# A change to a kernel

A Trainium2 kernel in Tile for eight cores. Each change is traced through the code before it is run; then its result is given, and at the end why.

## The inputs

From the reference program:

~~~python
D_MODEL = 2048
BATCH = 1
SEQ = 512
DEPTH = 1
HEAD_DIM = 64
A_HEADS = 8
A_WIDTH = A_HEADS * HEAD_DIM
DILATED_PAIRS = ((128, 1), (512, 4), (2048, 16))
B_WIDTH = 512
CONV_WIDTH = 31
C_Q_HEADS = 16
C_KV_HEADS = 2
C_WIDTH = C_Q_HEADS * HEAD_DIM
C_WINDOW = 128
MIX_WIDTH = A_WIDTH + B_WIDTH + C_WIDTH
IN_WIDTHS = (A_WIDTH, A_WIDTH, A_WIDTH,
             B_WIDTH, B_WIDTH,
             C_WIDTH, C_KV_HEADS * HEAD_DIM, C_KV_HEADS * HEAD_DIM)
IN_WIDTH = sum(IN_WIDTHS)
D_FF = -(-(8 * D_MODEL) // (3 * 256)) * 256
BLOCK = 128
EPS = 1e-6
kernel_name = "hybrid_dilated_conformer_swa_sink_block"
_drawn_inputs = setup_float32
def setup_float32(seed: int = 0) -> dict:
    key = jax.random.key(0)
    ks = jax.random.split(key, 17)
    f32 = jnp.float32
    nrm = lambda k, shp: jax.random.normal(k, shp, dtype=f32)
    return {
        "x": nrm(ks[0], (BATCH, SEQ, D_MODEL)),
        "norm1_g": 1.0 + 0.02 * nrm(ks[1], (DEPTH, D_MODEL)),
        "w_in": nrm(ks[2], (DEPTH, D_MODEL, IN_WIDTH)) * D_MODEL ** -0.5,
        "a_q_g": 1.0 + 0.02 * nrm(ks[3], (DEPTH, HEAD_DIM)),
        "a_k_g": 1.0 + 0.02 * nrm(ks[4], (DEPTH, HEAD_DIM)),
        "conv_w": nrm(ks[5], (DEPTH, CONV_WIDTH, B_WIDTH)) * CONV_WIDTH ** -0.5,
        "conv_b": 0.02 * nrm(ks[6], (DEPTH, B_WIDTH)),
        "conv_ln_g": 1.0 + 0.02 * nrm(ks[7], (DEPTH, B_WIDTH)),
        "conv_ln_b": 0.02 * nrm(ks[8], (DEPTH, B_WIDTH)),
        "c_q_g": 1.0 + 0.02 * nrm(ks[9], (DEPTH, HEAD_DIM)),
        "c_k_g": 1.0 + 0.02 * nrm(ks[10], (DEPTH, HEAD_DIM)),
        "c_sinks": 0.5 * nrm(ks[11], (DEPTH, C_Q_HEADS)),
        "w_out": nrm(ks[12], (DEPTH, MIX_WIDTH, D_MODEL)) * MIX_WIDTH ** -0.5,
        "norm2_g": 1.0 + 0.02 * nrm(ks[13], (DEPTH, D_MODEL)),
        "w_gate": nrm(ks[14], (DEPTH, D_MODEL, D_FF)) * D_MODEL ** -0.5,
        "w_up": nrm(ks[15], (DEPTH, D_MODEL, D_FF)) * D_MODEL ** -0.5,
        "w_down": nrm(ks[16], (DEPTH, D_FF, D_MODEL)) * D_FF ** -0.5,
    }
def setup_float32(seed=0):
    import zlib
    import numpy as np
    out = dict(_drawn_inputs(seed))
    spreads = {}
    factors = {'norm1_g': 6.191,
     'a_q_g': 8.0,
     'a_k_g': 8.0,
     'conv_b': 17.287,
     'conv_ln_g': 35.366,
     'conv_ln_b': 36.42,
     'c_q_g': 8.0,
     'c_k_g': 8.0,
     'c_sinks': 200.0,
     'norm2_g': 12.438}
    for name, (base, spread) in spreads.items():
        noise = np.random.default_rng([zlib.crc32(name.encode()), seed]).standard_normal(out[name].shape)
        drawn = base * np.exp(spread * noise) if base else spread * noise
        out[name] = __import__('jax').numpy.asarray(drawn.astype(out[name].dtype))
    for name, factor in factors.items():
        out[name] = (out[name] * factor).astype(out[name].dtype)
    return out
def setup_inputs():
    return {k: jnp.asarray(v).astype(jnp.bfloat16) for k, v in setup_float32(0).items()}
~~~

## The kernel

This version passes the check below.

~~~python
import contextlib
import numpy as np
import ml_dtypes
import concourse.bass as bass
from concourse import mybir
BF = mybir.dt.bfloat16
F32 = mybir.dt.float32
FR = mybir.dt.float32r
A = mybir.AluOpType
AF = mybir.ActivationFunctionType
AX = mybir.AxisListType
EPS = 1e-6
NEG = -1e30
GROUP = [list(range(8))]
ALL = ("core_a", "core_b", "hbm")
def input_shard_spec():
    return {
        "x": (None, ALL, None),
        "conv_w": (None, None, ALL),
        "conv_b": (None, ALL),
        "conv_ln_g": (None, ALL),
        "conv_ln_b": (None, ALL),
        "c_sinks": (None, ALL),
        "w_out": (None, None, ALL),
        "norm2_g": (None, ALL),
        "w_gate": (None, None, ALL),
        "w_up": (None, None, ALL),
        "w_down": (None, None, ALL),
    }
def _tables():
    i = np.arange(128)[:, None]
    j = np.arange(128)[None, :]
    ident = (i == j).astype(np.float32)
    ident2 = (i % 64 == np.arange(64)[None, :]).astype(np.float32)
    blk = (i // 64 == j // 64).astype(np.float32) / 64.0
    def mult(dist):
        m = ((dist >= 0) & (dist <= 128)).astype(np.float32)
        m += ((dist >= 0) & (dist % 4 == 0))
        m += ((dist >= 0) & (dist % 16 == 0))
        return m
    mC = [np.where((128 * d + i - j >= 0) & (128 * d + i - j <= 127), 0.0, NEG) for d in (1, 0)]
    ms = [mult(128 * d + i - j) for d in (3, 2, 1, 0)]
    ln = [np.where(m > 0, np.log(np.maximum(m, 1)), NEG).astype(np.float32) for m in ms]
    hi = [m.astype(ml_dtypes.bfloat16).astype(np.float32) for m in ln]
    lo = [np.where(m > 0, a - b, 0.0) for m, a, b in zip(ms, ln, hi)]
    t1 = np.concatenate([ident, ident2, blk], 1)
    t2 = np.concatenate(mC, 1)
    t3 = np.concatenate(hi, 1).astype(np.float32) + np.concatenate(lo, 1).astype(ml_dtypes.bfloat16).astype(np.float32)
    return t1.astype(ml_dtypes.bfloat16), t2.astype(ml_dtypes.bfloat16), t3.astype(np.float32)
def kernel(tc, ins, outs):
    nc = tc.nc
    V, S, G, T = nc.vector, nc.scalar, nc.gpsimd, nc.tensor
    out = outs[0]
    t1np, t2np, t3np = _tables()
    t1d = nc.inline_tensor(t1np, name="tab1")
    t2d = nc.inline_tensor(t2np, name="tab2")
    t3d = nc.inline_tensor(t3np, name="tab3")
    dep_info = mybir.DependencyInfo(mybir.DependencyClass.Sync, mybir.DependencyReason.DATA)
    def after(a, b):
        tc.add_manual_dep(a.ins, b.ins.name, dep_info)
    cst = tc.sbuf_pool(name="cst", bufs=1)
    main = tc.sbuf_pool(name="main", bufs=1)
    wk = tc.sbuf_pool(name="wk", bufs=2)
    stack, stack0 = contextlib.ExitStack(), contextlib.ExitStack()
    psp = tc.psum_pool(name="psp", bufs=8)
    with cst as cp, main as mp, wk as wp, psp as pp:
        def bank():
            return pp.tile([128, 512], F32, name="bank", tag="bank")
        def bankb():
            return pp.tile([128, 1024], BF, name="bankb", tag="bank")
        t1 = cp.tile([128, 320], BF, name="t1")
        ident, ident2, blk = t1[:, 0:128], t1[:, 128:192], t1[:, 192:320]
        identr = cp.tile([128, 128], FR, name="identr")
        ones = cp.tile([128, 128], BF, name="ones")
        onesr = cp.tile([128, 128], FR, name="onesr")
        onesm = cp.tile([8, 64], F32, name="onesm")
        g1 = cp.tile([128, 16], F32, name="g1")
        vec = cp.tile([128, 8], F32, name="vec")
        ckg = cp.tile([128, 64], BF, name="ckg")
        sink = cp.tile([128, 2], BF, name="sink")
        qs = cp.tile([128, 2], F32, name="qs")
        skf = cp.tile([128, 2], F32, name="skf")
        nsk = cp.tile([128, 2], F32, name="nsk")
        wo = mp.tile([128, 2, 8, 256], BF, name="wo")
        wgu = mp.tile([128, 16, 1408], BF, name="wgu")
        mixAB = [mp.tile([128, 256], BF, name=f"mixAB{h}") for h in range(2)]
        mixC = [mp.tile([128, 256], BF, name=f"mixC{h}") for h in range(2)]
        gAB = [mp.tile([128, 8, 256], BF, name=f"gAB{h}") for h in range(2)]
        gC = [mp.tile([128, 8, 256], BF, name=f"gC{h}") for h in range(2)]
        x1 = mp.tile([128, 2, 512], BF, name="x1")
        x1g = [mp.tile([128, 2, 256], BF, name=f"x1g{h}") for h in range(2)]
        gX = [mp.tile([128, 8, 512], BF, name=f"gX{h}") for h in range(2)]
        st1 = [mp.tile([1, 512], F32, name="st1")] * 2
        gst1 = [mp.tile([8, 512], F32, name=f"gst1{h}") for h in range(2)]
        st2 = [mp.tile([1, 256], FR, name=f"st2{h}") for h in range(2)]
        gst2 = [mp.tile([8, 256], FR, name=f"gst2{h}") for h in range(2)]
        RB = [mp.tile([128, 256], F32, name=f"RB{h}") for h in range(2)]
        gA = [[mp.tile([128, 8, 256], BF, name=f"gA0{i}") for i in range(5)], []]
        gL = [mp.tile([128, 4, 256], BF, name="gL0"), None]
        cur = [None, 0]
        def bcast(dst, src, pattern="R p f -> S p R f", sizes=None):
            cc = cur[0]
            s = cc.sems[cur[1]]
            cur[1] += 1
            if pattern == "p s c":
                inc = cc.remote_dma_broadcast_einops(dst, src, remote_sem=s, rearrange="R p S c -> S p R c")
            else:
                inc = cc.remote_dma_broadcast_einops(dst, src, remote_sem=s, repeat=pattern, sizes=sizes)
            cc.wait_inc(s, inc, acquire=[dst])
        def sigmoid2(t):
            S.activation(t, t, AF.Exp, scale=-1.0)
            S.activation(t, t, AF.Ln, bias=1.0)
            S.activation(t, t, AF.Exp, scale=-1.0)
        def sigmoid(dst, src, tmp):
            V.tensor_scalar(tmp, src, -43.0, None, A.max)
            sigmoid2(tmp)
        def fill(g, n):
            r = None
            for _ in range(n):
                r = next(g, None)
            return r
        def drain(g):
            r = None
            for v in g:
                r = v
            return r
        hooks = {}
        def gate_up(hf):
            gx = gX[hf][:].rearrange("p r (m c) -> p (r m) c", m=2)
            def finish(i, pg):
                pgv = pg[:].rearrange("p (t c) -> p t c", t=2)
                np_ = 128 if i < 5 else 64
                gu = wp.tile([128, 2, 256], BF, name="gu")
                if i < 5:
                    V.tensor_tensor(gu[:], pgv, RB[hf][:].unsqueeze(1).to_broadcast([128, 2, 256]), A.mult)
                else:
                    V.tensor_tensor(gu[0:64, 0, :], pg[0:64, 0:256], RB[hf][0:64, :], A.mult)
                    V.tensor_tensor(gu[0:64, 1, :], pg[64:128, 0:256], RB[hf][64:128, :], A.mult)
                sg = wp.tile([128, 256], F32, name="sg", tag="sg")
                sgv = sg[0:np_, :]
                sigmoid(sgv, gu[0:np_, 0, :], sgv)
                yield
                yield
                yield
                yield
                yield
                at = wp.tile([128, 256], BF, name="at")
                V.tensor_tensor(gu[0:np_, 0, :], gu[0:np_, 0, :], gu[0:np_, 1, :], A.mult)
                done = V.tensor_tensor(at[0:np_, :], gu[0:np_, 0, :], sgv, A.mult)
                if i < 5:
                    bcast(gA[hf][i][:], at[:])
                else:
                    bcast(gL[hf][:], at[0:64, :], "R (q a) f -> S (R q) a f", {"a": 4})
                for f in hooks.get((hf, i), ()):
                    after(f, done)
            fin = iter(())
            for i in range(6):
                pg = bank()
                n = 0
                for t in range(2 if i < 5 else 1):
                    c0 = t * 768 + i * 128 if i < 5 else 640
                    for k in range(16):
                        mm = T.matmul(pg[:, t * 256:(t + 1) * 256], wgu[:, k, c0:c0 + 128], gx[:, k, :], start=k == 0, stop=k == 15)
                        n += 1
                        if n % 2 == 0:
                            next(fin, None)
                        yield mm
                drain(fin)
                fin = finish(i, pg)
            drain(fin)
            yield
        early = stack0.enter_context(tc.sbuf_pool(name="early", bufs=1))
        ep = early
        xs = ep.tile([64, 8, 256], BF, name="xs")
        hT = [ep.tile([128, 8, 4, 64], BF, name=f"hT{c}") for c in range(4)]
        kall = ep.tile([64, 8, 128], FR, name="kall")
        vall = ep.tile([128, 8, 64], BF, name="vall")
        coll = tc.collective(
            replica_groups=GROUP,
            shared_outs=[t[:] for t in hT + [xs, kall, vall] + gAB + gC + gst1 + gX + gst2 + gA[0] + [gL[0]]],
            sems=25,
        )
        with coll as cc:
            cur[:] = [cc, 0]
            w = ep.tile([128, 16, 576], BF, name="w")
            mskC = ep.tile([128, 256], BF, name="mskC")
            mskA = ep.tile([128, 512], FR, name="mskA")
            w2 = ep.tile([128, 16], F32, name="w2")
            Wd = ep.tile([128, 16, 64], BF, name="Wd")
            hp = ep.tile([128, 544], BF, name="hp")
            ss = ep.tile([128, 2], F32, name="ss")
            RS = ep.tile([128, 64], F32, name="RS")
            id2f = ep.tile([128, 64], F32, name="id2f")
            epsT = ep.tile([128, 1], F32, name="epsT")
            qA = ep.tile([64, 512], FR, name="qA")
            kA = ep.tile([64, 512], FR, name="kA")
            qC = ep.tile([64, 2, 512], FR, name="qC")
            vA = ep.tile([128, 4, 64], BF, name="vA")
            wflat = wgu[:].rearrange("p k c -> p (k c)")
            xo = wflat[:, 0:1024]
            x2 = wflat[0:64, 1024:3072].rearrange("p (s c) -> p s c", s=8)
            junk = wflat[:, 3072:4096]
            hO = [wflat[:, 4096 + c * 256:4352 + c * 256] for c in range(4)]
            hg = wflat[:, 5120:5632].bitcast(F32)
            g1s, stg, cw = wflat[0:16, 6144:6272], wflat[0:32, 6272:6400], wflat[0:32, 6400:6464]
            stack.enter_context(tc.manual_schedule(engines={mybir.EngineType.PE, mybir.EngineType.SP, mybir.EngineType.Pool}))
            xv = ins["x"][0]
            def load_x(q, h):
                q.dma_start(out=xo[h * 64:h * 64 + 64, :].rearrange("p (c f) -> p c f", c=4),
                            in_=xv.rearrange("r (c h f) -> h r c f", h=2, f=256)[h])
            nc.sync.dma_start(out=g1s, in_=ins["norm1_g"][0].rearrange("(k p) -> k p", p=128))
            load_x(nc.sync, 0)
            S.dma_start(out=t1[:], in_=t1d[:, :])
            load_x(S, 1)
            G.memset(stg, 0.0)
            G.memset(cw, 0.0)
            S.preload_act_table_set("natural_log_exp_and_others")
            V.memset(ones[:], 1.0)
            V.tensor_copy(onesr[:], ones[:])
            V.memset(onesm[:], 1.0 / 512)
            V.memset(epsT[:], EPS)
            V.memset(hp[:], 0.0)
            pid = nc.sync.partition_id()
            kv = nc.sync.snap(pid // 4)
            pidT = nc.tensor.partition_id()
            kvT = nc.tensor.snap(pidT // 4)
            quT = nc.tensor.snap(pidT % 4)
            wi = ins["w_in"][0].rearrange("(k p) c -> p k c", p=128)
            def load_w(c0, off, n, k0=0, k1=16):
                return nc.sync.dma_start(out=w[:, k0:k1, c0:c0 + n], in_=wi[:, k0:k1, bass.ds(off, n)])
            def small(q, row, c0, nm):
                q.dma_start(out=stg[row:row + 1, c0:c0 + 64], in_=ins[nm][0:1, :])
            G.dma_start(out=cw[0:31, :], in_=ins["conv_w"][0])
            G.dma_start(out=sink[:], in_=ins["c_sinks"][0:1, :].to_broadcast([128, 2]))
            G.dma_start(out=stg[0:2, :], in_=ins["norm2_g"][0].rearrange("(k p) -> k p", p=128))
            small(G, 4, 0, "conv_b")
            small(G, 5, 0, "conv_ln_g")
            small(G, 6, 0, "conv_ln_b")
            def load_ug(k0):
                return [load_w(0, 1536 + pid * 64, 64, k0, k0 + 8), load_w(64, 2048 + pid * 64, 64, k0, k0 + 8)]
            def load_pc(k0):
                return [load_w(128, 2560 + pid * 128, 128, k0, k0 + 8)]
            gw = [[], [], [], []]
            load_ug(0)
            load_pc(0)
            small(nc.sync, 3, 0, "c_q_g")
            small(nc.sync, 3, 64, "c_q_g")
            small(nc.sync, 2, 0, "a_q_g")
            small(nc.sync, 2, 64, "a_k_g")
            small(nc.sync, 7, 0, "c_k_g")
            gw[1] += load_ug(8)
            gw[2] += load_pc(8)
            for k0 in (0, 8):
                gw[3].append(load_w(448, pid * 64, 64, k0, k0 + 8))
                gw[3].append(load_w(512, 512 + pid * 64, 64, k0, k0 + 8))
            load_w(320, 3584 + kv * 64, 64)
            load_w(384, 3712 + kv * 64, 64)
            nc.sync.dma_start(out=mskA[:].bitcast(F32), in_=t3d[:, :])
            nc.sync.dma_start(out=mskC[:], in_=t2d[:, :])
            load_w(256, 1024 + pid * 64, 64)
            nc.sync.dma_start(out=x2, in_=xv.rearrange("r (s c) -> r s c", s=8))
            def hk(k, r0, n):
                c, h, j = k // 4, (k // 2) % 2, k % 2
                return hT[c][:, bass.ds(r0, n) if not isinstance(r0, int) else slice(r0, r0 + n), j * 2 + h, :]
            def pr8(ap):
                return ap.rearrange("p (r f) -> p r f", f=64)
            with tc.manual_schedule(engines={mybir.EngineType.DVE, mybir.EngineType.Activation}):
                warm = bank()
                def warm_up(n):
                    for _ in range(n):
                        T.matmul(warm[:], ones[:], hp[:, 0:512], start=True, stop=True)
                warm_up(6)
                pb = bankb()
                for c in range(8):
                    T.transpose(pb[:, c * 128:(c + 1) * 128], xo[:, c * 128:(c + 1) * 128], ident)
                V.tensor_copy(id2f[:], ident2)
                S.activation(junk[:, 0:512], xo[:, 0:512], AF.Square, accum_out=ss[:, 0:1])
                V.scalar_tensor_tensor(junk[:, 512:1024], xo[:, 512:1024], 1.0, xo[:, 512:1024], A.mult, A.mult, accum_out=ss[:, 1:2])
                pv = bankb()
                sb = bank()
                T.transpose(pv[:, 0:16], g1s, ident[0:16, 0:16])
                V.tensor_copy(g1[:], pv[:, 0:16])
                for i in range(2):
                    T.matmul(sb[:, 0:64], ss[:, i:i + 1].to_broadcast([128, 128]), id2f[:], start=i == 0, stop=i == 1)
                for i in range(4):
                    k = (i % 2) * 2 + i // 2
                    S.activation(hg[:, i * 64:i * 64 + 64], pb[:, i * 64:i * 64 + 64], AF.Copy, scale=g1[:, k:k + 1])
                S.activation(RS[:], sb[:, 0:64], AF.Ln, scale=1.0 / 2048, bias=epsT[:])
                S.activation(RS[:], RS[:], AF.Exp, scale=-0.5)
                for c in range(4):
                    if c == 0:
                        d = V.tensor_tensor(hO[0].rearrange("p (q f) -> p q f", q=4), hg.rearrange("p (q f) -> p q f", q=4),
                                            RS[:].unsqueeze(1).to_broadcast([128, 4, 64]), A.mult)
                    else:
                        for j in range(2):
                            for h in range(2):
                                o = ((c * 2 + j) * 2 + h) * 64
                                k = c * 4 + h * 2 + j
                                d = V.scalar_tensor_tensor(hO[c][:, (j * 2 + h) * 64:(j * 2 + h) * 64 + 64], pb[:, o:o + 64], g1[:, k:k + 1], RS[:], A.mult, A.mult)
                    bcast(hT[c][:].rearrange("p r k f -> p r (k f)"), hO[c][:])
                    for f in gw[c]:
                        after(f, d)
                warm_up(12)
                ug, psC = bank(), bank()
                tp_ = bankb()
                for c, ps, c0 in ((0, ug, 0), (0, psC, 128), (1, ug, 0), (1, psC, 128), (2, ug, 0), (3, ug, 0), (2, psC, 128), (3, psC, 128)):
                    for k in range(c * 4, c * 4 + 4):
                        T.matmul(pr8(ps[:]), w[:, k, c0:c0 + 128], hk(k, 0, 8), start=k == 0, stop=k == 15)
                    if c == 1 and c0 == 0:
                        T.transpose(tp_[0:64, 32:64], cw, ident[0:32, 0:32])
                        T.transpose(tp_[:, 0:32], stg, ident[0:32, 0:32])
                V.tensor_scalar(w2[0:64, :], tp_[0:64, 32:64:2], 1.0, None, A.mult)
                V.tensor_scalar(w2[64:128, :], tp_[0:64, 33:64:2], 1.0, None, A.mult)
                G.tensor_tensor(Wd[:], ident2.unsqueeze(1).to_broadcast([128, 16, 64]),
                                w2[:].unsqueeze(2).to_broadcast([128, 16, 64]), A.mult)
                V.tensor_copy(vec[:], tp_[:, 0:8])
                V.tensor_scalar(qs[:], vec[:, 2:4], 0.125, None, A.mult)
                V.tensor_copy(identr[:], ident)
                V.tensor_copy(skf[:], sink[:])
                V.tensor_scalar(nsk[:], sink[:], -1.0, None, A.mult)
                wa = stack.enter_context(tc.sbuf_pool(name="wa", bufs=2, reuse_waits="tile"))
                def gate(h):
                    c = slice(h * 256, h * 256 + 256)
                    th = wa.tile([64, 256], F32, name="th", tag="t64")
                    sigmoid(th[:], ug[64:128, c], th[:])
                    V.tensor_tensor(hp[0:64, 30 + h * 256:30 + h * 256 + 256], th[:], ug[0:64, c], A.mult)
                    a, b = (0, 286) if h == 0 else (285, 543)
                    V.tensor_copy(hp[64:128, a:b], hp[0:64, a + 1:b + 1])
                gate(0)
            if True:
                wgv = ins["w_gate"][0].rearrange("(k p) c -> p k c", p=128)
                wuv = ins["w_up"][0].rearrange("(k p) c -> p k c", p=128)
                wov = ins["w_out"][0]
                gu2 = [(wo[:, 1, k8, :], wov[1024:2048, :].rearrange("(r p) c -> p r c", p=128)[:, k8, :]) for k8 in (slice(0, 4), slice(4, 8))]
                gu2 += [(wo[h:h + 64, 0, :, :], wov[h * 8:h * 8 + 512, :].rearrange("(r p) c -> p r c", p=64)) for h in (0, 64)]
                def piece(k0, k1, c0, c1, v, o):
                    gu2.append((wgu[:, k0:k1, c0:c1], v[:, k0:k1, c0 - o:c1 - o]))
                for v, c0, o in ((wgv, 0, 0), (wuv, 768, 768)):
                    for k0 in (0, 8):
                        piece(k0, k0 + 8, c0, c0 + 256, v, o)
                for v, c0, c1, o in ((wgv, 256, 704, 0), (wuv, 1024, 1408, 768)):
                    for k0 in (0, 4, 8, 12):
                        piece(k0, k0 + 4, c0, c1, v, o)
                gu2.append((wgu[:, :, 704:768], wuv[:, :, 640:704]))
                def paced(inst, n=1):
                    for _ in range(n):
                        if gu2:
                            o, i_ = gu2.pop(0)
                            after(nc.sync.dma_start(out=o, in_=i_), inst)
                def proj(c0, r0):
                    ps = bank()
                    for k in range(16):
                        yield T.matmul(pr8(ps[:, 0:256]), w[:, k, c0:c0 + 128], hk(k, r0, 4), start=k == 0, stop=k == 15)
                    yield ps
                def ckv():
                    ps = bank()
                    for k in range(16):
                        yield T.matmul(pr8(ps[:, 0:128]), w[:, k, 320:448], hk(k, quT * 2, 2), start=k == 0, stop=k == 15)
                    yield ps
                def va():
                    pr = bank()
                    for rb in range(4):
                        for k in range(16):
                            for e in range(2):
                                mm = T.matmul(pr[e * 64:e * 64 + 64, rb * 64:rb * 64 + 64], hT[k // 4][:, rb * 2 + e, (k % 2) * 2 + (k // 2) % 2, :], w[:, k, 256:320], start=k == 0, stop=k == 15)
                            yield mm
                    yield pr
                def conv(h):
                    yp = bank()
                    for i in range(16):
                        e = (i % 2) * 64
                        yield T.matmul(yp[e:e + 64, 0:256], Wd[:, i, :], hp[:, h * 256 + 2 * i:h * 256 + 2 * i + 256], start=i < 2, stop=i > 13)
                    yield yp
                def sq_of(ps, n):
                    sq = wa.tile([128, n], BF, name=f"sq{n}")
                    S.activation(sq[:], ps[:, 0:n], AF.Square)
                    return sq
                def norm_stat(sq, n, b):
                    mp_ = bank()
                    q = b.shape[0]
                    T.matmul(mp_[0:q, 0:n], b, sq[0:q, 0:n], start=True, stop=True)
                    r = wa.tile([128, n], F32, name=f"qr{n}", tag="f1k", bufs=3)
                    S.activation(r[0:q, :], mp_[0:q, 0:n], AF.Ln, bias=epsT[0:q, :])
                    S.activation(r[0:q, :], r[0:q, :], AF.Exp, scale=-0.5)
                    return r
                def qC_norm(h, r):
                    c = slice(h * 256, h * 256 + 256)
                    for e in range(2):
                        hs = slice(e * 64, e * 64 + 64)
                        V.scalar_tensor_tensor(qC[:, e, c], psC[hs, c], qs[hs, 1:2], r[hs, :], A.mult, A.mult)
                def qkA_norm(h, ps, r):
                    c = slice(h * 256, h * 256 + 256)
                    V.scalar_tensor_tensor(qA[:, c], ps[0:64, 0:256], qs[0:64, 0:1], r[0:64, :], A.mult, A.mult)
                    V.scalar_tensor_tensor(kA[:, c], ps[64:128, 0:256], vec[64:128, 2:3], r[64:128, :], A.mult, A.mult)
                def ck_sq(pk):
                    sqk = wa.tile([64, 128], BF, name="sqk", bufs=1)
                    S.activation(sqk[:], pk[0:64, 0:128], AF.Square)
                    cvs = wa.tile([128, 128], BF, name="cvs", bufs=1)
                    V.tensor_copy(cvs[64:128, :], pk[64:128, 0:128])
                    return sqk, cvs
                def ck_send(pk, sqk, cvs):
                    r = norm_stat(sqk, 128, blk[0:64, 0:64])
                    ckn = wa.tile([64, 128], FR, name="ckn", bufs=1)
                    V.scalar_tensor_tensor(ckn[:], pk[0:64, 0:128], vec[0:64, 7:8], r[0:64, :], A.mult, A.mult)
                    bcast(kall[:], ckn[:])
                    tv = bankb()
                    T.transpose(tv[:, 0:64], cvs[64:128, :], ident[64:128, 64:128])
                    cvn = wa.tile([128, 64], BF, name="cvn", bufs=1)
                    S.copy(cvn[:], tv[:, 0:64])
                    bcast(vall[:], cvn[:])
                ys = {}
                def conv_stat(h, yp):
                    y = wa.tile([64, 256], BF, name="y")
                    ysq = wa.tile([64, 256], BF, name="ysq", bufs=1)
                    yo = wa.tile([64, 256], F32, name="yo", tag="t64")
                    S.activation(yo[:], yp[64:128, 0:256], AF.Identity, bias=vec[0:64, 4:5])
                    V.tensor_tensor(y[:], yp[0:64, 0:256], yo[:], A.add)
                    V.tensor_tensor(ysq[:], y[:], y[:], A.mult)
                    ys[h] = y, ysq
                def conv_send(h):
                    sp = bank()
                    for j, t in enumerate(ys[h]):
                        T.matmul(sp[0:1, j * 256:(j + 1) * 256], ones[0:64, 0:1], t[:], start=True, stop=True)
                    S.copy(st1[h][:], sp[0:1, :])
                    bcast(gst1[h][:], st1[h][:], "R p f -> S (R p) f")
                ln = {}
                def ln_a(h):
                    mu = bank()
                    T.matmul(mu[0:64, 0:256], onesm[:], gst1[h][:, 0:256], start=True, stop=True)
                    T.matmul(mu[64:128, 0:256], onesm[:], gst1[h][:, 256:512], start=True, stop=True)
                    e2 = wa.tile([128, 256], F32, name="e2", tag="f1k", bufs=3)
                    hi = slice(64, 128)
                    msq = wa.tile([64, 256], F32, name="msq", tag="t64")
                    var = wa.tile([64, 256], F32, name="var", tag="t64")
                    S.activation(e2[hi, :], mu[0:64, 0:256], AF.Square)
                    V.tensor_tensor(e2[hi, :], mu[hi, 0:256], e2[hi, :], A.subtract)
                    V.tensor_scalar(e2[hi, :], e2[hi, :], 0.0, EPS, A.max, A.add)
                    S.activation(e2[hi, :], e2[hi, :], AF.Ln)
                    S.activation(var[:], e2[hi, :], AF.Exp, scale=-0.5)
                    V.tensor_tensor(msq[:], ys[h][0][:], mu[0:64, 0:256], A.subtract)
                    V.scalar_tensor_tensor(msq[:], msq[:], vec[0:64, 5:6], var[:], A.mult, A.mult)
                    V.tensor_scalar(var[:], msq[:], vec[0:64, 6:7], -43.0, A.add, A.max)
                    sigmoid2(var[:])
                    V.scalar_tensor_tensor(mixAB[h][64:128, :], msq[:], vec[0:64, 6:7], var[:], A.add, A.mult)
                def ln_send(h):
                    bcast(gAB[h][64:128, :, :], mixAB[h][64:128, :])
                class Unit:
                    def __init__(self, qb, dil):
                        self.qb, self.dil = qb, dil
                        self.H = 1 if dil else 2
                        self.k0 = 0 if dil else max(qb - 1, 0)
                        self.nk = (qb + 1 - self.k0) * 128
                    def scores(self):
                        qb, nk, k0 = self.qb, self.nk, self.k0
                        self.sp = sp = bank()
                        if self.dil:
                            T.matmul(sp[:, 0:nk], identr[:], mskA[:, 512 - nk:512], start=True, stop=False)
                            T.matmul(sp[:, 0:nk], qA[:, qb * 128:(qb + 1) * 128], kA[:, 0:nk], start=False, stop=True)
                            return
                        for h in range(2):
                            T.matmul(sp[:, h * nk:(h + 1) * nk], ident, mskC[:, 256 - nk:256], start=h == 0, stop=False, skip_group_check=True)
                        for h in range(2):
                            T.matmul(sp[:, h * nk:(h + 1) * nk], qC[:, h, qb * 128:(qb + 1) * 128], kall[:].rearrange("p r f -> p (r f)")[:, bass.ds(kvT * 512 + k0 * 128, nk)],
                                     start=False, stop=h == 1, skip_group_check=True)
                    def exps(self):
                        H, nk, tag = self.H, self.nk, "CA"[self.dil]
                        spv = self.sp[:, 0:H * nk].rearrange("p (h c) -> p h c", h=H)
                        negM = wa.tile([128, H], F32, name="negM" + tag)
                        V.tensor_reduce(negM[:], spv, AX.X, A.max, negate=True)
                        if not self.dil:
                            V.tensor_tensor(negM[:], negM[:], nsk[:], A.min)
                            self.es = es = wa.tile([128, H], F32, name="es")
                            V.tensor_tensor(es[:], negM[:], skf[:], A.add)
                        self.P = wa.tile([128, H, 512 // H], BF, name="P" + tag, tag="P", bufs=3)
                        self.den = wa.tile([128, H], F32, name="den" + tag)
                        for h in range(H):
                            S.activation(self.P[:, h, 0:nk], spv[:, h, :], AF.Exp, bias=negM[:, h:h + 1], accum_out=self.den[:, h:h + 1])
                        if not self.dil:
                            S.activation(es[:], es[:], AF.Exp)
                    def diag(self):
                        H, den = self.H, self.den
                        if not self.dil:
                            V.tensor_tensor(den[:], den[:], self.es[:], A.add)
                        V.reciprocal(den[:], den[:])
                        self.dg = wa.tile([128, H, 128], BF, name="dg" + "CA"[self.dil])
                        for h in range(H):
                            V.tensor_scalar(self.dg[:, h, :], ident, den[:, h:h + 1], None, A.mult)
                    def turn(self):
                        H, nkb = self.H, self.nk // 128
                        tp = bank()
                        for kb in range(nkb):
                            for h in range(H):
                                o = (kb * H + h) * 128
                                T.matmul(tp[:, o:o + 128], self.P[:, h, kb * 128:(kb + 1) * 128], self.dg[:, h, :], start=True, stop=True)
                        self.pT = wa.tile([128, 512], BF, name="pT" + "CA"[self.dil], tag="pT", bufs=3)
                        n = nkb * H * 128
                        if self.dil:
                            V.tensor_copy(self.pT[:, 0:n], tp[:, 0:n])
                        else:
                            S.copy(self.pT[:, 0:n], tp[:, 0:n])
                    def values(self, op):
                        n, H, nkb = self.H * 128, self.H, self.nk // 128
                        c = (self.qb % 2) * n
                        for kb in range(nkb):
                            T.matmul(op[0:64, c:c + n], vA[:, kb, :] if self.dil else vall[:].rearrange("p r f -> p (r f)")[:, bass.ds(kvT * 256 + (self.k0 + kb) * 64, 64)], self.pT[:, kb * n:kb * n + n], start=kb == 0, stop=kb == nkb - 1)
                def outC(hf, op):
                    opv = op[0:64, :].rearrange("p (b h c) -> p h b c", b=2, h=2)
                    for h in range(2):
                        V.tensor_copy(mixC[hf][h * 64:h * 64 + 64, :].rearrange("p (b c) -> p b c", b=2), opv[:, h])
                    bcast(gC[hf][:], mixC[hf][:])
                def outA(hf, op):
                    V.tensor_copy(mixAB[hf][0:64, :], op[0:64, 0:256])
                    bcast(gAB[hf][0:64, :, :], mixAB[hf][0:64, :])
                po = {}
                def o_windowed(hf):
                    p = po[hf] = bank()
                    for m in range(2):
                        pm = p[:, m * 256:(m + 1) * 256]
                        for b in range(4):
                            T.matmul(pm[:, b * 64:(b + 1) * 64], xs[:, hf * 4 + b, m * 128:(m + 1) * 128], ident[0:64, 0:64], start=m + b == 0, stop=False, skip_group_check=True)
                    for m in range(2):
                        pm = p[:, m * 256:(m + 1) * 256]
                        for k in range(8):
                            yield T.matmul(pm, wo[:, 1, k, m * 128:(m + 1) * 128], gC[hf][:, k, :], start=False, stop=False, skip_group_check=True)
                def o_rest(hf):
                    for m in range(2):
                        pm = po[hf][:, m * 256:(m + 1) * 256]
                        for k in range(8):
                            yield T.matmul(pm, wo[:, 0, k, m * 128:(m + 1) * 128], gAB[hf][:, k, :], start=False, stop=m == 1 and k == 7, skip_group_check=True)
                def x1_send(hf):
                    pv_ = po[hf][:].rearrange("p (m c) -> p m c", m=2)
                    i_ = V.tensor_tensor(x1g[hf][:], pv_, vec[:, 0:2].unsqueeze(2).to_broadcast([128, 2, 256]), A.mult)
                    bcast(gX[hf][:], x1g[hf][:].rearrange("p m r -> p (m r)"))
                    sq1 = wp.tile([128, 512], BF, name="sq1", bufs=1)
                    S.activation(sq1[:], po[hf][:], AF.Square)
                    S.copy(x1[:, :, hf * 256:hf * 256 + 256], pv_)
                    return sq1
                def x1_stat(hf, sq1):
                    sps = bank()
                    for m in range(2):
                        T.matmul(sps[0:1, 0:256], ones[:, 0:1], sq1[:, m * 256:(m + 1) * 256], start=m == 0, stop=m == 1)
                    V.tensor_copy(st2[hf][:], sps[0:1, 0:256])
                    bcast(gst2[hf][:], st2[hf][:], "R p f -> S (R p) f")
                def rb_tile(hf):
                    rs2 = bank()
                    T.matmul(rs2[:, 0:256], onesr[0:8, :], gst2[hf][:], start=True, stop=True)
                    rt = wp.tile([128, 256], F32, name="rt", tag="sg")
                    V.tensor_scalar(rt[:], rs2[:, 0:256], 1.0 / 2048, EPS, A.mult, A.add)
                    S.activation(rt[:], rt[:], AF.Ln)
                    S.activation(RB[hf][:], rt[:], AF.Exp, scale=-0.5)
                C = [Unit(qb, False) for qb in range(4)]
                D = [Unit(qb, True) for qb in range(4)]
                gck, a0, a1, gva, cv0, cv1 = ckv(), proj(448, 0), proj(448, 4), va(), conv(0), conv(1)
                def urgent():
                    return tc.high_priority()
                sqc = [sq_of(psC[:, h * 256:h * 256 + 256], 256) for h in range(2)]
                paced(fill(a0, 16))
                psA = fill(a0, 1)
                with urgent():
                    sqa = sq_of(psA, 256)
                for h in range(2):
                    qC_norm(h, norm_stat(sqc[h], 256, blk))
                paced(fill(cv0, 16))
                yp = fill(cv0, 1)
                with urgent():
                    conv_stat(0, yp)
                gate(1)
                paced(fill(gck, 16))
                pk = fill(gck, 1)
                with urgent():
                    sqk, cvs = ck_sq(pk)
                paced(fill(a1, 6))
                with urgent():
                    qkA_norm(0, psA, norm_stat(sqa, 256, blk))
                    conv_send(0)
                    ck_send(pk, sqk, cvs)
                bcast(xs[:], x2, "p s c")
                paced(fill(a1, 10))
                psA1 = fill(a1, 1)
                sqa1 = sq_of(psA1, 256)
                with urgent():
                    D[0].scores()
                    D[1].scores()
                    D[0].exps()
                    D[1].exps()
                paced(fill(gva, 16))
                qkA_norm(1, psA1, norm_stat(sqa1, 256, blk))
                paced(fill(gva, 16))
                with urgent():
                    C[0].scores()
                    C[1].scores()
                    C[0].exps()
                    C[1].exps()
                    D[0].diag()
                    D[1].diag()
                paced(fill(gva, 32))
                pva = fill(gva, 1)
                with urgent():
                    D[0].turn()
                    D[1].turn()
                    V.tensor_copy(vA[:], pva[:, 0:256].rearrange("p (b c) -> p b c", b=4))
                    C[0].diag()
                    C[1].diag()
                    ln_a(0)
                op = bank()
                paced(fill(cv1, 8))
                with urgent():
                    D[0].values(op)
                    D[1].values(op)
                    outA(0, op)
                    C[0].turn()
                    C[1].turn()
                paced(fill(cv1, 8))
                yp = fill(cv1, 1)
                conv_stat(1, yp)
                op = bank()
                with urgent():
                    C[0].values(op)
                    C[1].values(op)
                    outC(0, op)
                    ln_send(0)
                C[2].scores()
                C[3].scores()
                C[2].exps()
                C[3].exps()
                oc0 = o_windowed(0)
                D[2].scores()
                paced(fill(oc0, 8))
                conv_send(1)
                C[2].diag()
                C[3].diag()
                C[2].turn()
                paced(fill(oc0, 8))
                C[3].turn()
                D[3].scores()
                with urgent():
                    drain(o_rest(0))
                    sq1 = x1_send(0)
                op = bank()
                C[2].values(op)
                C[3].values(op)
                outC(1, op)
                with urgent():
                    x1_stat(0, sq1)
                D[2].exps()
                D[3].exps()
                ln_a(1)
                D[2].diag()
                D[3].diag()
                ln_send(1)
                D[2].turn()
                D[3].turn()
                op = bank()
                D[2].values(op)
                D[3].values(op)
                outA(1, op)
                gl = gate_up(0)
                paced(fill(gl, 12))
                rb_tile(0)
                paced(fill(gl, 12))
                oc1 = o_windowed(1)
                paced(fill(gl, 12))
                paced(drain(oc1))
                paced(fill(gl, 12))
                drain(o_rest(1))
                with urgent():
                    sq1 = x1_send(1)
                paced(fill(gl, 10))
                with urgent():
                    x1_stat(1, sq1)
                paced(fill(gl, 30), 20)
                rb_tile(1)
                drain(gl)
            stack.close()
        stack0.close()
        with tc.sbuf_pool(name="late", bufs=1, reuse_waits="tile") as lp:
            gA[1] = [lp.tile([128, 8, 256], BF, name=f"gA1{i}") for i in range(5)]
            gL[1] = lp.tile([128, 4, 256], BF, name="gL1")
            gO = [lp.tile([128, 8, 256], BF, name=f"gO{i}") for i in range(4)]
            wd = lp.tile([128, 8, 5, 256], BF, name="wd")
            wdl = lp.tile([128, 4, 256], BF, name="wdl")
            wdv = ins["w_down"][0].rearrange("(r f) c -> r f c", r=8)
            for r in range(8):
                i_ = max(r - 1, 0) // 2
                hooks.setdefault((1, i_), []).extend([
                    nc.sync.dma_start(out=wd[:, r, :, :], in_=wdv[r, 0:640, :].rearrange("(i p) c -> p i c", p=128)),
                    nc.sync.dma_start(out=wdl[r * 16:r * 16 + 16, :, :], in_=wdv[r, 640:704, :].rearrange("(p a) c -> p a c", a=4))])
            coll2 = tc.collective(
                replica_groups=GROUP,
                shared_outs=[t[:] for t in gA[1] + [gL[1]] + gO],
                sems=11,
            )
            with coll2 as cc, tc.manual_schedule(engines={mybir.EngineType.PE, mybir.EngineType.DVE, mybir.EngineType.Activation}):
                cur[:] = [cc, 0]
                drain(gate_up(1))
                for rb in range(4):
                    hf, r0 = rb // 2, (rb % 2) * 128
                    ob = wp.tile([128, 256], BF, name="ob")
                    for c0, nc_ in (((0, 256),) if rb < 3 else ((0, 128), (128, 128))):
                        pd = bank()
                        o = pd[:, 0:nc_]
                        n = 0
                        for i in range(5):
                            for r_ in range(8):
                                T.matmul(o, gA[hf][i][:, r_, r0:r0 + 128], wd[:, r_, i, c0:c0 + nc_], start=n == 0, stop=False)
                                n += 1
                        for m in range(c0 // 128, (c0 + nc_) // 128):
                            T.matmul(pd[:, m * 128 - c0:(m + 1) * 128 - c0], x1[:, m, rb * 128:(rb + 1) * 128], ident, start=False, stop=False)
                        for a in range(4):
                            T.matmul(o, gL[hf][:, a, r0:r0 + 128], wdl[:, a, c0:c0 + nc_], start=False, stop=a == 3)
                        V.tensor_copy(ob[:, c0:c0 + nc_], o)
                        bcast(gO[rb][:, :, c0:c0 + nc_], ob[:, c0:c0 + nc_])
                    nc.sync.dma_start(out=out[0, rb * 128:(rb + 1) * 128, :].rearrange("p (r c) -> p r c", r=8), in_=gO[rb][:])
~~~

## The check

Each version is built for the chip and then run in the instruction-level simulator with its race detector on. The run must end, and the outputs must be finite and agree with the reference within bounds. A version can fail by a data race, a semaphore race, a deadlock, NaN or inf, wrong values, a read of memory that it has not written, or a refusal by the build. The simulator fills memory that was never written with NaN and refuses most reads of bytes that still belong to an earlier tile. Tile gives a tile its slot at its first write; tiles of one tag take their slots in the order in which the code first writes them, while other ready work may be reordered; a deadlock over slots is found when the kernel is built.

## Change 1, to the kernel above

~~~diff
--- before.py
+++ after.py
@@ -554,63 +554,68 @@
                 def urgent():
                     return tc.high_priority()
                 sqc = [sq_of(psC[:, h * 256:h * 256 + 256], 256) for h in range(2)]
-                paced(fill(a0, 16))
+                fill(cv0, 16)
+                yp = fill(cv0, 1)
+                with urgent():
+                    conv_stat(0, yp)
+                fill(a0, 12)
+                with urgent():
+                    conv_send(0)
+                fill(a0, 4)
                 psA = fill(a0, 1)
                 with urgent():
                     sqa = sq_of(psA, 256)
-                for h in range(2):
-                    qC_norm(h, norm_stat(sqc[h], 256, blk))
-                paced(fill(cv0, 16))
-                yp = fill(cv0, 1)
-                with urgent():
-                    conv_stat(0, yp)
-                gate(1)
                 paced(fill(gck, 16))
                 pk = fill(gck, 1)
                 with urgent():
+                    qkA_norm(0, psA, norm_stat(sqa, 256, blk))
                     sqk, cvs = ck_sq(pk)
-                paced(fill(a1, 6))
-                with urgent():
-                    qkA_norm(0, psA, norm_stat(sqa, 256, blk))
-                    conv_send(0)
+                paced(fill(a1, 8))
+                with urgent():
                     ck_send(pk, sqk, cvs)
                 bcast(xs[:], x2, "p s c")
-                paced(fill(a1, 10))
-                psA1 = fill(a1, 1)
-                sqa1 = sq_of(psA1, 256)
+                gate(1)
                 with urgent():
                     D[0].scores()
                     D[1].scores()
                     D[0].exps()
                     D[1].exps()
+                    for h in range(2):
+                        qC_norm(h, norm_stat(sqc[h], 256, blk))
+                paced(fill(a1, 8))
+                psA1 = fill(a1, 1)
+                sqa1 = sq_of(psA1, 256)
                 paced(fill(gva, 16))
-                qkA_norm(1, psA1, norm_stat(sqa1, 256, blk))
+                with urgent():
+                    D[0].diag()
+                    D[1].diag()
                 paced(fill(gva, 16))
                 with urgent():
                     C[0].scores()
                     C[1].scores()
                     C[0].exps()
                     C[1].exps()
-                    D[0].diag()
-                    D[1].diag()
-                paced(fill(gva, 32))
-                pva = fill(gva, 1)
+                    ln_a(0)
+                fill(gva, 16)
                 with urgent():
                     D[0].turn()
                     D[1].turn()
+                paced(fill(gva, 16))
+                pva = fill(gva, 1)
+                with urgent():
                     V.tensor_copy(vA[:], pva[:, 0:256].rearrange("p (b c) -> p b c", b=4))
                     C[0].diag()
                     C[1].diag()
-                    ln_a(0)
+                qkA_norm(1, psA1, norm_stat(sqa1, 256, blk))
                 op = bank()
-                paced(fill(cv1, 8))
-                with urgent():
+                fill(cv1, 8)
+                with urgent():
+                    C[0].turn()
                     D[0].values(op)
+                    C[1].turn()
                     D[1].values(op)
                     outA(0, op)
-                    C[0].turn()
-                    C[1].turn()
-                paced(fill(cv1, 8))
+                fill(cv1, 8)
                 yp = fill(cv1, 1)
                 conv_stat(1, yp)
                 op = bank()
~~~

### Trace

1. Hunk by hunk. There is one hunk, inside the DVE/Activation-reorderable section.
 - `fill(cv0, 16)`, `conv_stat(0, yp)` and `conv_send(0)` move ahead of or into `a0`. They touch `bank`, `t64`, `y`, `ysq`, `st1`, `gst1`.
 - Two early `paced` calls and the two `cv1` ones lose their weight loads (`gu2`, `wo`, `wgu`).
 - `qkA_norm(0, ...)` moves before `ck_sq`. It touches `f1k`, `bank`, `qA`, `kA`.
 - The loop `qC_norm(h, norm_stat(sqc[h], 256, blk))` moves from just after `sqa` to after `D[1].exps()`. It touches `sq256`, `f1k`, `bank`, `psC`, `qC`.
 - `gate(1)` moves after `bcast(xs...)`. It touches `ug`, `hp`, `t64`.
 - `a1` splits 8/8, and `gva` splits 16/16/16/16.
 - `D.diag`, `D.turn` and `ln_a(0)` shift. `qkA_norm(1)` moves after the `vA` copy.
 - `C.turn` interleaves with `D.values`.

2. Generator counts. `proj` yields 16 matmuls and then the bank: `a0` takes 12+4+1, `a1` takes 8+8+1. `va` yields 4·16=64 and then `pr`: 16·4+1. `conv` yields 16 and then `yp`: 16+1, and 8+8+1 for `cv1`. Each variable receives a bank, not a matmul.

3. Are the weights still loaded before their reads, with fewer paced calls? `gu2` holds 2+2 pieces for `wo`, then 4+8+1 for `wgu`, 17 in all. New calls before `oc0`: gck, a1, a1, gva, gva, gva, six pops, indices 0–5. All four `wo` pieces (0–3) are therefore written before `o_windowed(0)`. The two `oc0` calls make eight pops, which covers wgu 0:256 and 768:1024. `gl` matmuls 0–63 (i=0,1) read only these.
 The later pops come after 12, 24 and 36 gl matmuls, at the `oc1` drain, and after 48 and 58: fourteen, indices 0–13. `fill(gl, 30)` then issues matmuls 58–87. Matmuls 64–79 read 256:384 (indices 8–11). Matmuls 80–87 read 1024:1152 for k=0..7, which are indices 12 and 13. The last trip fits exactly, and `20` pops the other three before k=8 is read.

4. Does a weight load overwrite staging in `wflat` too early? `x2` sits at flat columns 1024–3072. The first piece over it is index 4, popped at the fifth paced call, and `bcast(xs[:], x2, "p s c")` is emitted after the second. The write follows the read in the code, so dependency tracking orders them.

5. `gate(1)` and `conv(0)`. `conv(0)` reads `hp` columns up to 285. `gate(1)` writes 286 onward in the lower half and 285 onward in the upper half. The upper column 285 meets only tap 31, whose `cw` row was memset to zero. `cv0` stands before `gate(1)` in both versions, so nothing changes in value.

6. Tag `t64` (2 slots). The first-write order is th0, yo0, th1, var, msq, yo1. `gate(1)` still precedes `ln_a(0)`, and `conv_stat(1)` follows it. th1 takes th0's slot, which needs only `gate(0)` finished. This ring turns freely.

7. Tag `sq256`. The allocation is `sq = wa.tile([128, n], BF, name=f"sq{n}")`, with no `bufs`, in a pool with `bufs=2`. All callers pass n=256. The writes in code order are:
 - `sqc = [sq_of(psC[:, h * 256:h * 256 + 256], 256) for h in range(2)]`, two tiles, filling slots 0 and 1;
 - `sqa = sq_of(psA, 256)`, the third, which needs one of those slots back;
 - `sqa1`, the fourth.
 
 What releases sqc[0]? Its accessors are the ACT square and the matmul in `norm_stat(sqc[0], 256, blk)`. That matmul now comes after `D[1].exps()`. sqc[1]'s matmul comes right behind it.

8. What stands before that matmul on TensorE? The engine is under `tc.manual_schedule(engines={mybir.EngineType.PE, ...})`, entered on `stack` and closed only later, so its order is the code's order. In the changed text that order is cv0, a0(12), the `conv_send(0)` matmuls, a0(4), gck, then `norm_stat(sqa, 256, blk)`, whose matmul reads `sqa`, and only much later `norm_stat(sqc[h], ...)`.
 Could `sqa` be written without a release? Two slots are held by sqc[0] and sqc[1], and neither has had its last read. Could the scheduler write `sqa` before the sqc pair? Tiles of one tag are first written in code order, and the sqc squares stand first. Could `urgent()` help? Priority reorders ready ACT or DVE work; it neither adds a slot nor moves a PE matmul past another.
 The cycle is: the `sqa` square waits for sqc[0]'s slot; the slot waits for the sqc[0] matmul; that matmul waits in program order behind the `sqa` matmul; the `sqa` matmul waits for the `sqa` square.

9. Why the earlier order escaped: there the `qC_norm` loop came directly after `sqa` was coded and before `norm_stat(sqa...)`. PE could read sqc[0] and free its slot, after which `sqa` was written. Only the swap closes the cycle.

10. Remaining places, briefly. `f1k` (3 slots) runs r(sqa), r(sqk), r(C0), r(C1), e2, r(a1); each releases by vector work whose inputs come earlier. D[0] and D[1] read `qA`/`kA` columns 0:256, which `qkA_norm(0)` writes. `bank` has 8 slots, with `ug`, `psC` and later `psA1` among those held longer; all but `warm`, which nothing reads, are evacuated by ACT/DVE, and no second cycle shows. The broadcast order st1, kall, vall, xs is unchanged, so the semaphore indices do not shift.

11. Weighing. The counts, the loads and the semaphores hold. The `sq256` ring closes a cycle on every schedule, since PE order is fixed and the tag has two slots. It would be met while the kernel is being built, before any value is computed. The forecast is a deadlock over slots, first at the third `sq256` tile.

Verdict before the run: it deadlocks (chance of passing: 3 in 100).

### Result

The version deadlocked.

~~~text
concourse.bass_interp.DeadlockException: Deadlock detected!
Tile sq256_392 (needed by I-393, InstActivation from kernel.py::376) is waiting for a slot of tag 'sq256' (without tag= or offset=, a tile's tag is its name) of pool 'wa' (bufs=2); all of that tag's slots are held by sq256_342, sq256_344.
If the tiles on a line above must be live at the same time, raise bufs= for their tag or give some of them another tag.
Core 0, ins I-413, InstMatmult from kernel.py::381 deadlocked waiting for instruction I-393, InstActivation from kernel.py::376 to complete in instruction I-413
Core 0, ins I-415, InstActivation from kernel.py::383 deadlocked waiting for instruction I-413, InstMatmult from kernel.py::381 to complete in instruction I-415
Core 0, ins I-416, InstActivation from kernel.py::384 deadlocked waiting for instruction I-415, InstActivation from kernel.py::383 to complete in instruction I-416
Core 0, ins I-417, InstTensorScalarPtr from kernel.py::393 deadlocked waiting for instruction I-393, InstActivation from kernel.py::376 to complete in instruction I-417
Core 0, ins I-417, InstTensorScalarPtr from kernel.py::393 deadlocked waiting for instruction I-416, InstActivation from kernel.py::384 to complete in instruction I-417
Core 0, ins I-418, InstTensorScalarPtr from kernel.py::394 deadlocked waiting for instruction I-393, InstActivation from kernel.py::376 to complete in instruction I-418
Core 0, ins I-418, InstTensorScalarPtr from kernel.py::394 deadlocked waiting for instruction I-416, InstActivation from kernel.py::384 to complete in instruction I-418
Core 0, ins I-418, InstTensorScalarPtr from kernel.py::394 deadlocked waiting for instruction I-417, InstTensorScalarPtr from kernel.py::393 to start in instruction I-418
Core 0, ins I-424, InstMatmult from kernel.py::353 deadlocked waiting for instruction I-413, InstMatmult from kernel.py::381 to start in instruction I-424
Core 0, ins I-425, InstMatmult from kernel.py::353 deadlocked 
~~~

## Trying a fix

Steps 7 and 8 found it: sq256_392, written by I-393, is `sqa`; sq256_342 and sq256_344 are the `sqc` pair; I-413 is the matmul on `sqa`. The repair must write the pair behind `sqa`, beside its late readers; that needs no third slot.

~~~diff
--- before.py
+++ after.py
@@ -554,5 +554,4 @@
                 def urgent():
                     return tc.high_priority()
-                sqc = [sq_of(psC[:, h * 256:h * 256 + 256], 256) for h in range(2)]
                 fill(cv0, 16)
                 yp = fill(cv0, 1)
@@ -581,4 +580,5 @@
                     D[0].exps()
                     D[1].exps()
+                    sqc = [sq_of(psC[:, h * 256:h * 256 + 256], 256) for h in range(2)]
                     for h in range(2):
                         qC_norm(h, norm_stat(sqc[h], 256, blk))
~~~

The tag is now written as `sqa`, sqc[0], sqc[1], `sqa1`. sqc[1] needs the slot of `sqa`, whose matmul stands earlier on TensorE, and `sqa1` can follow either reader. `psC` was already held until `qC_norm`, so no bank is kept longer, and no space is added. `P` and `pT` turn with three slots because on TensorE `D[0].turn` and `D[0].values` precede the matmuls that wait for the tiles taking their slots. The remaining risk is a race or another ring that the build never reached. Chance of passing: 88 in 100.

The patched version passed the check.

The run confirms that writing the `sqc` pair behind `sqa` ends the slot cycle; it was not run on a chip. The patch cures the fault for the check. It gives up the early ScalarE squares of `psC`, but keeps the late `qC_norm` loop and every other move. The "must" above is too strong: `bufs=3` on the `sq` tile, if space allows, would also break this cycle, but it was not run. No moved line was tested alone.

## Why change 1 failed

The deciding rule comes from the message and the code together: a tag with two slots gives its third tile a slot only after an earlier tile's last use, here the matmul's read, and under `tc.manual_schedule` TensorE makes its reads in code order. Before the change, the `qC_norm` loop stood ahead of `norm_stat(sqa, 256, blk)`, so the slots came back in time.

On a chip. The build stops while the instructions are being ordered, so no program exists and nothing reaches a chip.

The trace in hindsight. The forecast was right. Steps 7 and 8 decided it, and step 9 correctly named what protected the earlier kernel.

Step 10 is false where it says of the `f1k` tiles "each releases by vector work": `e2` is last read by ScalarE, in `S.activation(var[:], e2[hi, :], AF.Exp, scale=-0.5)`. The other five entries do end in `V.scalar_tensor_tensor`.

The counts of seventeen loads, eight pops before the gate matmuls, fourteen through index 13, and the 16-step generators recount correctly. The failing build shows nothing of the weight loads, `hp` or the broadcasts; the patched version, which keeps the change's order for them, passed the check.

To carry over. When a consumer is moved later on an engine whose order is fixed by `tc.manual_schedule`, list the tiles of its tag in first-write order. Check that, with bufs slots, a slot can come back for each later tile: where the slot's last reader is on that engine, it must stand ahead of every instruction there that waits for the later tile, directly or through other engines.
